# A change to a kernel

A Trainium2 kernel in raw Bass. Each change is traced through the code before it is run; then its result is given, and at the end why.

## The inputs

From the reference program:

~~~python
D_MODEL = 1024
BATCH = 1
SEQ = 256
DEPTH = 1
DEC_BATCH = 8
DEC_SEQ = 4
PAST_LEN = 2048
PAGE_SIZE = 128
D_MIX = D_MODEL
D_RET = D_MIX // 2
D_MOBA = D_MIX - D_RET
RET_HEADS = 4
RET_DK = D_RET // RET_HEADS
RET_DV = D_RET // RET_HEADS
RET_CHUNK = 128
MOBA_HEADS = 8
MOBA_HD = D_MOBA // MOBA_HEADS
MOBA_BLOCK = 256
MOBA_TOPK = 3
MOBA_Q_BLOCK = 64
N_EXPERTS = 32
TOP_K = 4
D_FF = D_MODEL
SWIGLU_LIMIT = 7.0
SWIGLU_ALPHA = 1.702
ROPE_BASE = 10000.0
EPS = 1e-5
D_IN = 4 * D_RET + 3 * D_MOBA
SPLIT_POINTS = (D_RET, 2 * D_RET, 3 * D_RET, 4 * D_RET, 4 * D_RET + D_MOBA, 4 * D_RET + 2 * D_MOBA)
NEG = -1e30
kernel_name = 'hymba_retention_moba_moe_step'
_drawn_inputs = setup_inputs
def setup_inputs(seed: int = 0) -> dict:
    key = jax.random.key(seed)
    ks = jax.random.split(key, 18)
    f32 = jnp.float32
    n_pages = PAST_LEN // PAGE_SIZE
    n_used = DEC_BATCH * n_pages
    n_phys = n_used + n_used // 4
    def nrm(k, shape, s):
        return jax.random.normal(k, shape, f32) * s
    return {
        'x_prompt': nrm(ks[0], (BATCH, SEQ, D_MODEL), 1.0),
        'x_sample': nrm(ks[1], (DEC_BATCH, DEC_SEQ, D_MODEL), 1.0),
        'cache_k': nrm(ks[2], (DEPTH, n_phys, PAGE_SIZE, MOBA_HEADS, MOBA_HD), 1.0),
        'cache_v': nrm(ks[3], (DEPTH, n_phys, PAGE_SIZE, MOBA_HEADS, MOBA_HD), 1.0),
        'state_ret': nrm(ks[4], (DEPTH, DEC_BATCH, RET_HEADS, RET_DK, RET_DV), 0.3),
        'page_table': jax.random.permutation(ks[5], n_phys)[:n_used].reshape(DEC_BATCH, n_pages).astype(jnp.int32),
        'norm1_g': 1.0 + nrm(ks[6], (DEPTH, D_MODEL), 0.02),
        'w_in': nrm(ks[7], (DEPTH, D_MODEL, D_IN), D_MODEL ** -0.5),
        'ret_norm_g': 1.0 + nrm(ks[8], (DEPTH, D_RET), 0.02),
        'w_out': nrm(ks[9], (DEPTH, D_MIX, D_MODEL), D_MIX ** -0.5),
        'norm2_g': 1.0 + nrm(ks[10], (DEPTH, D_MODEL), 0.02),
        'router_w': nrm(ks[11], (DEPTH, D_MODEL, N_EXPERTS), D_MODEL ** -0.5),
        'router_b': nrm(ks[12], (DEPTH, N_EXPERTS), 0.01),
        'w_gate_up': nrm(ks[13], (DEPTH, N_EXPERTS, D_MODEL, 2 * D_FF), D_MODEL ** -0.5),
        'b_gate_up': nrm(ks[14], (DEPTH, N_EXPERTS, 2 * D_FF), 0.01),
        'w_down': nrm(ks[15], (DEPTH, N_EXPERTS, D_FF, D_MODEL), D_FF ** -0.5),
        'b_down': nrm(ks[16], (DEPTH, N_EXPERTS, D_MODEL), 0.01),
        'final_norm_g': 1.0 + nrm(ks[17], (D_MODEL,), 0.02),
    }
def setup_inputs(seed=0):
    import zlib
    import numpy as np
    out = dict(_drawn_inputs(seed))
    spreads = {}
    factors = {'b_gate_up': 8.0, 'b_down': 8.0, 'final_norm_g': 2.853}
    for name, (base, spread) in spreads.items():
        noise = np.random.default_rng([zlib.crc32(name.encode()), seed]).standard_normal(out[name].shape)
        drawn = base * np.exp(spread * noise) if base else spread * noise
        out[name] = __import__('jax').numpy.asarray(drawn.astype(out[name].dtype))
    for name, factor in factors.items():
        out[name] = (out[name] * factor).astype(out[name].dtype)
    return out
~~~

## The kernel

This version passes the check below. Parts that the changes do not touch are left out, as marked.

~~~python
from contextlib import ExitStack
import numpy as np
import concourse.bass as bass
from concourse import mybir
F32 = mybir.dt.float32
I32 = mybir.dt.int32
U32 = mybir.dt.uint32
ALU = mybir.AluOpType
ACT = mybir.ActivationFunctionType
AXX = mybir.AxisListType.X
P = 128
D = 1024
KC = D // P
LP = 256
NS = 32
SEQS = 8
PAGES = 16
TILES = 3
TOK = LP + NS
COLS = (P, P, NS)
# ... lines 21 to 28 left out
EPS = 1e-5
RH = 4
MH = 8
SCALE = 64 ** -0.5
# ... lines 33 to 38 left out
GAMMA = [1.0 - 2.0 ** (-5 - h) for h in range(RH)]
def shape_constants():
    parts = []
    def put(name, a):
        full = np.zeros((P, a.shape[1]), np.float32)
# ... lines 44 to 49 stand in the diff
    ang = [(p.astype(np.float32)[:, None] * inv[None]).astype(np.float32) for p in pos]
    for name, f in (("cos", np.cos), ("sin", np.sin)):
        t = np.zeros((P, TILES * half), np.float32)
        for n, a in enumerate(ang):
            t[: len(a), n * half:(n + 1) * half] = f(a.astype(np.float64))
        put(name, t)
    lg = np.log1p(-np.exp2(-5.0 - np.arange(RH)))
    n = np.arange(P)
    rel = n[None, :] - n[:, None]
    decay = [np.where(rel >= 0, np.exp(np.maximum(rel, 0) * g), 0.0) * KSCALE for g in lg]
    put("decay", np.concatenate(decay, 1))
    seq, step = np.arange(NS) // 4, np.arange(NS) % 4
    same = seq[:, None] == seq[None, :]
    srel = step[None, :] - step[:, None]
    put("decay_s", np.concatenate(
        [np.where(same & (srel >= 0), np.exp(np.maximum(srel, 0) * g), 0.0) * KSCALE for g in lg], 1))
    qd = np.zeros((P, TILES * RH))
    kd = np.zeros((P, TILES * RH))
    for t in range(TILES):
        m, chunk = (n, P) if t < 2 else (step, 4)
        qd[: len(m), t * RH:(t + 1) * RH] = np.exp((m[:, None] + 1.0) * lg)
        kd[: len(m), t * RH:(t + 1) * RH] = np.exp((chunk - 1.0 - m[:, None]) * lg) * KSCALE
    put("q_dec", qd)
    put("k_dec", kd)
    put("causal", np.where(n[None, :] <= n[:, None], 0.0, NEG))
    own = np.full((P, 2, NS), NEG)
    for g in range(2):
        for r in range(P):
            s, i = 4 * g + r // 32, r % 4
            own[r, g, 4 * s:4 * s + i + 1] = 0.0
    put("own_mask", own.reshape(P, -1))
    put("seq_mask", (seq[:, None] == np.arange(SEQS)[None]) * 1.0)
    valid = np.ones((P, TILES))
# ... lines 83 to 89 stand in the diff
    put("ones", np.ones((P, P)))
    table, at = {"late": (first_late, 0)}, 0
    for name, a in parts:
        table[name] = (at, a.shape[1])
        at += a.shape[1]
    return table, np.ascontiguousarray(np.concatenate([a for _, a in parts], 1))
class Ring:
    def __init__(self, banks, full, empty):
        self.banks, self.full, self.empty, self.n, self.base = banks, full, empty, 0, 0
    def bank(self):
        return self.banks[self.n % 2]
# ... lines 101 to 103 left out
    def filled(self, instruction):
        instruction.then_inc(self.full, 1)
        self.n += 1
        return self.n
    def wait_full(self, eng):
        eng.wait_ge(self.full, self.base + (self.n + 1))
    def emptied(self, instruction):
        instruction.then_inc(self.empty, 1)
        self.n += 1
        return self.n
# ... lines 114 to 118 left out
def build_kernel(nc, t, table, outs):
    with ExitStack() as ctx:
        def sem(name):
            return ctx.enter_context(nc.semaphore(name))
        ncols = table["late"][0]
        late_cols = sum(c for _, c in table.values()) - ncols
        WORDS = 53176
        arena = ctx.enter_context(nc.sbuf_tensor("arena", [P, WORDS], F32))
        psum = ctx.enter_context(nc.psum_tensor("psum", [P, 8, 512], F32))
        def at(start, *dims):
            flat = arena[:, start:start + int(np.prod(dims))]
            if len(dims) == 1:
                return flat
            names = "abcd"[:len(dims)]
            return flat.rearrange(f"p ({' '.join(names)}) -> p {' '.join(names)}",
                                  **dict(zip(names, dims)))
# ... lines 135 to 137 left out
        DN = 16384
        dn = at(DN, KC, D)
        kt_sb = at(DN, 2, 4, 4, P)
        x_sb = at(DN + 4096, TILES, D)
        pt_prompt = at(DN, 24, P)
        s_prompt = at(DN + 4096, 24, P)
        rot_q = at(DN, TILES, RH, P)
        rot_k = at(DN + 1536, TILES, RH, P)
        rq_t = at(DN + 3072, RH, TOK)
        rk_t = at(DN + 4224, RH, TOK)
        k_dec = at(DN + 5376, TILES, RH, P)
# ... lines 149 to 151 left out
        consts = at(C0, ncols)
        def const(name):
            a, n = table[name]
            return consts[:, a:a + n]
        ident = const("ident")
        cur = C0 + ncols
        gain = at(cur, 20); cur += 20
        gain_in = at(cur, P); cur += P
        stat = at(cur, 64); cur += 64
# ... lines 161 to 163 left out
        page_sb = at(cur, SEQS * PAGES)[0:1].bitcast(I32); cur += SEQS * PAGES
# ... lines 165 to 167 left out
        HT = cur; cur += 2304
        h_t = at(HT, KC, TOK)
        Z = cur; cur += 4608
        z = at(Z, 3, TILES, 512)
# ... lines 172 to 178 left out
        MX = cur; cur += 2304
        mix_t = at(MX, KC, TOK)
# ... lines 181 to 185 left out
        tmp = at(Q, TILES, RH, P)
# ... lines 187 to 189 left out
        qdm = at(HT, RH, SEQS, 36)
        qdm_flat = at(HT, RH, 288)
        qd_t = at(HT + 1152, RH, P)
        st2 = at(HT + 1664, RH, P)
        v_blk = at(SR, SEQS, P)
        y = at(SR, TILES, D)
        f_gain = at(SR + 3072, D)
        h2_t = at(HT, KC, TOK)
        hn = at(Z, TILES, D)
        out2 = at(Z + 3072, D)
        xt = at(KV, KC, P)
        x_nat = at(KV + 1024, D)
# ... lines 202 to 206 left out
        sel = at(KV + 4608, TILES, 2, SLOTS)
        selg = at(KV + 4992, TILES, 2, SLOTS)
        sgt = at(KV + 5376, TILES * P)
        esel = at(KV + 5760, 2, SLOTS)
        bgu = at(KV + 5888, F2)
        assert KV + 5888 + F2 <= HT
        y_out = hn
        lg = at(Q, TILES, E)
        top_v = at(Q + 96, TILES, 8)
        top_i = at(Q + 120, TILES, 8).bitcast(U32)
        top_f = at(Q + 144, TILES, 4)
        top_w = at(Q + 156, TILES, 4)
        hot = at(Q + 168, TILES, 4, E)
        hotw = at(Q + 552, TILES, 4, E)
        picked = at(Q + 936, TILES, E)
# ... lines 222 to 225 left out
        before = at(Q + 1114, 2, 64)
# ... lines 227 to 231 left out
        picked_off = at(Q + 2594, TILES, E)
        late = at(Q + 3328 - late_cols, late_cols)
        assert Q + 3328 - late_cols >= Q + 2690
        def late_const(name):
            a, n = table[name]
            return late[:, a - ncols:a - ncols + n]
        iota, earlier, ones = late_const("iota"), late_const("earlier"), late_const("ones")
        rw = at(C0 + table["cos"][0], KC, E)
        rb = at(C0 + table["cos"][0] + KC * E, E)
        assert (KC + 1) * E <= table["cos"][1] + table["sin"][1]
        rankm = at(MX + 288, TILES, E + 2)
        gates = at(MX + 390, TILES, E + 2)
        x_p = t["x_prompt"][0].rearrange("(t p) d -> p t d", p=P)
        x_s = t["x_sample"].rearrange("s i d -> (s i) d")
        w_in = t["w_in"][0].rearrange("(k p) e -> p k e", p=P)
        w_out = t["w_out"][0].rearrange("(k p) e -> p k e", p=P)
        w_gu = t["w_gate_up"][0]
        w_dn = t["w_down"][0]
        ck = t["cache_k"][0].rearrange("n p h d -> n p (h d)")
        cv = t["cache_v"][0].rearrange("n p h d -> n p (h d)")
        n_phys = ck.shape[0]
# ... lines 253 to 267 stand in the diff
        v_used, o_norm = sem("v_used"), sem("o_norm")
        p_bias, p_exp, p_probs = map(sem, ("p_bias", "p_exp", "p_probs"))
        mvs_ready, mk_stored, mv_stored = map(sem, ("mvs_ready", "mk_stored", "mv_stored"))
        rot_done, kdec_ready, qdec_ready, vblk_ready = map(sem, (
            "rot_done", "kdec_ready", "qdec_ready", "vblk_ready"))
        state_new, state_stored, st2_ready = map(sem, ("state_new", "state_stored", "st2_ready"))
        sig_ready, var_ready, std_ready, ret_ready = map(sem, (
            "sig_ready", "var_ready", "std_ready", "ret_ready"))
        wo_full, y_zero, y_ready, y_std, y_rstd, hn_ready = map(sem, (
            "wo_full", "y_zero", "y_ready", "y_std", "y_rstd", "hn_ready"))
        lg_full, d4_ready, e4_ready, gates_ready, rank_full = map(sem, (
            "lg_full", "d4_ready", "e4_ready", "gates_ready", "rank_full"))
        gt_full, rank_ready, moe_zero = map(sem, ("gt_full", "rank_ready", "moe_zero"))
        over_ready, work_ready = sem("over_ready"), sem("work_ready")
        gu_in = [sem(f"gu_in{i}") for i in range(KC)]
        dn_in = [sem(f"dn_in{i}") for i in range(4)]
        gu_used, dn_used, u_read, esel_ready = map(sem, (
            "gu_used", "dn_used", "u_read", "esel_ready"))
        glu_ready, sigm_ready, a_ready, at_full, at_ready, out_ready = map(sem, (
            "glu_ready", "sigm_ready", "a_ready", "at_full", "at_ready", "out_ready"))
        comb_full, comb_added, sgt_full, sgt_ready = map(sem, (
            "comb_full", "comb_added", "sgt_full", "sgt_ready"))
        lin_ready, selg_eq, qdm_zero = sem("lin_ready"), sem("selg_eq"), sem("qdm_zero")
        sel_ready, selg_ready, x_full, xnat_ready, xt_full, xt_ready = map(sem, (
            "sel_ready", "selg_ready", "x_full", "xnat_ready", "xt_full", "xt_ready"))
        picked_ready = sem("picked_ready")
        sq_ready, f_rstd, yo_ready, stored = map(sem, ("sq_ready", "f_rstd", "yo_ready", "stored"))
# ... lines 295 to 303 left out
        def _(pe):
            A = Ring((0, 1), a_full, a_empty)
            V = Ring((2, 3), d_full, d_empty)
            mm, tr = nc.tensor.matmul, nc.tensor.transpose
            def transposes(ring, blocks, rows=P):
                ring.wait_empty(pe)
                b = ring.bank()
# ... lines 311 to 316 left out
            def project(b):
# ... lines 318 to 321 left out
                for tile, ring in ((0, A), (1, V)):
                    ring.wait_empty(pe)
                    for k in range(KC):
                        last = mm(psum[:, ring.bank(), :], lhs[:, k, tile * P:(tile + 1) * P],
# ... lines 326 to 329 left out
                for k in range(KC):
                    for j in range(4):
                        last = mm(psum[NS * j:NS * (j + 1), ring.bank(), 0:P],
# ... lines 333 to 335 left out
                mark[f"block{b}"] = (ring.full, ring.n)
# ... lines 337 to 341 left out
            def z_transposes(slot, sample_ring, before=()):
                got = []
                for tile, ring in ((0, A), (1, V), (2, sample_ring)):
                    r = COLS[tile]
                    n = transposes(ring, [z[0:r, slot, tile, c * P:(c + 1) * P] for c in range(4)], r)
                    got.append((ring, n))
                return got
            pe.sem_inc(qk_done, 2)
            pe.sem_inc(s_evac, 1)
            pe.sem_inc(u_read, 1)
            pe.wait_ge(consts_in, 16)
# ... lines 353 to 362 stand in the diff
            mq = project(0)
            mk = project(1)
            evacuated(mq)
            mqt = z_transposes(0, A)
            evacuated(mk)
# ... lines 368 to 370 left out
            pe.wait_ge(qblk_ready, 1)
# ... lines 372 to 412 left out
            def own_transposes(g):
                pe.wait_ge(own_probs, g + 1)
                V.wait_empty(pe)
                return V.filled(tr(psum[0:NS, V.bank(), 0:P], own_s[:, g, :], ident))
# ... lines 417 to 440 left out
            for u in range(6):
                V.wait_empty(pe)
                heads = HEADS0[4 * u:4 * u + 4] if u < 2 else HEADS1[2 * (u - 2):2 * (u - 2) + 2]
                for n, h in enumerate(heads):
                    r = 64 * (h % 2)
                    tile, w = (0, P) if u < 2 else (1, LP)
                    last = mm(psum[:, V.bank(), n * w:(n + 1) * w],
# ... lines 448 to 462 left out
            for half, ring in ((0, A), (1, V)):
                ring.wait_empty(pe)
                b = ring.bank()
# ... lines 466 to 477 left out
            mark["prompt_o"] = [(A.full, A.n), (V.full, V.n)]
# ... lines 479 to 489 left out
            for src, sample_ring in ((rot_q, A), (rot_k, V)):
                for tile, ring in ((0, A), (1, V), (2, sample_ring)):
                    r = COLS[tile]
# ... lines 493 to 615 left out
            pe.wait_ge(router_in, 32)
# ... lines 617 to 646 left out
            def combine(m):
                pe.wait_ge(sgt_ready, m + 1)
                pe.wait_ge(out_ready, m * 2 + 1)
                for u in range(6):
# ... lines 651 to 653 left out
                    w = COLS[tile]
# ... lines 655 to 657 left out
            def pair(n, ahead):
                pe.wait_ge(xt_ready, n + (1 if ahead else 2))
                pe.wait_ge(esel_ready, n + (1 if ahead else 2))
                for e in range(2):
                    pe.wait_ge(u_read, n * 2 + (e + 1))
                    lhs = slice(SLOTS * e, SLOTS * (e + 1))
# ... lines 664 to 714 left out
            pe.sem_inc(out_ready, 1)
            pe.sem_inc(sgt_full, 1)
# ... lines 717 to 730 left out
        def _(act):
            A = Ring((0, 1), a_full, a_empty)
            chain = [0]
            def link(ins):
                chain[0] += 1
                ins.then_inc(act_step, 1)
                act.wait_ge(act_step, chain[0])
            def copy(out, in_, scale=1.0):
                return nc.scalar.activation(out, in_, ACT.Copy, scale=scale)
            def evacuate(out, rows=P, width=512):
                A.wait_full(act)
                A.emptied(copy(out, psum[0:rows, A.bank(), 0:width]))
            def evacuate_sample(out):
                A.wait_full(act)
                for j in range(4):
                    ins = copy(out[:, P * j:P * (j + 1)], psum[NS * j:NS * (j + 1), A.bank(), 0:P])
                A.emptied(ins)
            def evacuate_scaled(dst, w, tile, chunks, gains):
                A.wait_full(act)
                for n, k in enumerate(chunks):
                    ins = copy(dst[:, k, tile * P:tile * P + w],
                               psum[:, A.bank(), n * w:(n + 1) * w], scale=gains[:, k:k + 1])
                A.emptied(ins)
            def evacuate_t(dst, tile):
                w = COLS[tile]
                A.wait_full(act)
                A.emptied(copy(dst[:, 0:4, tile * P:tile * P + w],
# ... lines 758 to 787 stand in the diff
                    A.loop(i * 8)
                    for j in range(4):
                        for s in range(2):
                            if s == 0:
                                act.wait_ge(qk_done, i * 4 + (16 * g + j + 1))
                            evacuate(kt_sb[:, j % 2, s].rearrange("p c t -> p (c t)"))
                    act.wait_ge(qk_done, i * 4 + (16 * g + 4 + 2))
                    copy(s_raw[:, g, bass.ds(i * 512, 512)], psum[:, 4, :]).then_inc(s_evac, 1)
                A.leave(4, 8)
            def probabilities(g):
                act.wait_ge(soft_bias, g + 1)
                for b in range(8):
                    s = s_raw[:, g, 256 * b:256 * (b + 1)]
                    ins = nc.scalar.activation(s, s, ACT.Exp, bias=sm[:, g, 24 + b:25 + b],
                                               scale=SCALE, accum_out=sm[:, g, 40 + b:41 + b])
                ins.then_inc(probs_ready, 1)
                nc.scalar.activation(own_s[:, g, :], own_s[:, g, :], ACT.Exp,
                                     bias=sm[:, g, 32:33], scale=SCALE,
                                     accum_out=sm[:, g, 48:49]).then_inc(own_probs, 1)
            def evacuate_pt(v):
                if v >= 2:
# ... lines 809 to 815 stand in the diff
                ins = nc.scalar.activation(s_prompt[:, b, :], s_prompt[:, b, :], ACT.Exp,
                                           bias=pm[:, 16 + b:17 + b], scale=SCALE,
                                           accum_out=pm[:, 32 + b:33 + b])
            for h in range(MH):
                s = s_prompt[:, 8 + 2 * h:10 + 2 * h, :]
                ins = nc.scalar.activation(s, s, ACT.Exp, bias=pm[:, 24 + h:25 + h], scale=SCALE,
                                           accum_out=pm[:, 40 + h:41 + h])
# ... lines 823 to 829 stand in the diff
                evacuate(pt_prompt[:, 4 * u:4 * u + 4, :].rearrange("p b t -> p (b t)"))
            probabilities(1)
            A.wait_full(act)
            A.emptied(copy(mix_t[:, 4:6, 0:LP], psum[:, A.bank(), :].rearrange("p (c w) -> p c w", c=2)))
# ... lines 834 to 843 stand in the diff
            evacuate_t(rk_t, 0)
            evacuate(qd_t.rearrange("p h t -> p (h t)"))
            evacuate_pt(5)
            evacuate(st1.rearrange("p h t -> p (h t)"))
            act.wait_ge(qdec_ready, 1)
            act.wait_ge(kdec_ready, 1)
            def evacuate_retention(tile):
                evacuate(ret_o[0:COLS[tile], tile].rearrange("p h d -> p (h d)"), rows=COLS[tile])
# ... lines 852 to 859 left out
            nc.scalar.activation(stat[:, 36:48], stat[:, 24:36], ACT.Sqrt, scale=1.0 / P,
                                 bias=const("eps")).then_inc(std_ready, 1)
# ... lines 862 to 864 left out
            def root(n, tile):
                act.wait_ge(y_ready, n + 1)
                link(nc.scalar.activation(x_nat, y[:, tile, :], ACT.Square,
                                          accum_out=stat[:, 9 + tile:10 + tile]))
                nc.scalar.activation(stat[:, 12 + tile:13 + tile], stat[:, 9 + tile:10 + tile], ACT.Sqrt,
                                     scale=1.0 / D, bias=const("eps")).then_inc(y_std, 1)
            def scaled(n, tile):
                act.wait_ge(y_rstd, n + 1)
                copy(hn[:, tile, :], y[:, tile, :], scale=stat[:, 15 + tile:16 + tile])\
# ... lines 874 to 888 left out
            def gathered(n):
                act.wait_ge(x_full, n + 1)
                copy(x_nat.rearrange("p (a b) -> p a b", a=2), psum[:, 3:5, :]).then_inc(xnat_ready, 1)
            def gathered_t(n):
                act.wait_ge(xt_full, n + 1)
                for k in range(KC):
                    ins = copy(xt[:, k, :], psum[:, 6 + k // 4, P * (k % 4):P * (k % 4 + 1)],
                               scale=gain[:, 8 + k:9 + k])
                ins.then_inc(xt_ready, 1)
            def pair(n, ahead):
                for e in range(2):
                    act.wait_ge(glu_ready, n * 2 + (e + 1))
                    nc.scalar.activation(sg_sb, g_sb, ACT.Sigmoid, scale=ALPHA).then_inc(sigm_ready, 1)
                    if e == 0:
                        act.wait_ge(sgt_full, n + 2)
                        copy(sgt, psum[:, 7, 0:TILES * P]).then_inc(sgt_ready, 1)
# ... lines 905 to 907 left out
                    copy(at_sb.rearrange("p q t -> p (q t)"), psum[:, 5, :]).then_inc(at_ready, 1)
# ... lines 909 to 911 left out
                    for g in range(2):
                        ins = copy(out2[64 * e:64 * (e + 1), 512 * g:512 * (g + 1)],
                                   psum[64 * g:64 * (g + 1), 2, :])
                    ins.then_inc(out_ready, 1)
# ... lines 916 to 927 left out
            for tile in range(3):
                act.wait_ge(comb_added, more * 6 + (6 * PAIRS + 2 * (tile + 1)))
                link(nc.scalar.activation(x_nat, y[:, tile, :], ACT.Square,
                                          accum_out=stat[:, 50 + tile:51 + tile]))
                nc.scalar.activation(stat[:, 53 + tile:54 + tile], stat[:, 50 + tile:51 + tile], ACT.Sqrt,
                                     scale=1.0 / D, bias=const("eps")).then_inc(sq_ready, 1)
        @block.vector
        def _(dve):
# ... lines 936 to 938 left out
            def link(ins):
                chain[0] += 1
                ins.then_inc(dve_step, 1)
                dve.wait_ge(dve_step, chain[0])
            def evacuate(out, rows=P, width=512):
                V.wait_full(dve)
                V.emptied(v.tensor_copy(out, psum[0:rows, V.bank(), 0:width]))
            def evacuate_sample(out):
                V.wait_full(dve)
                for j in range(4):
                    ins = v.tensor_copy(out[:, P * j:P * (j + 1)], psum[NS * j:NS * (j + 1), V.bank(), 0:P])
                V.emptied(ins)
            def evacuate_scaled(dst, w, tile, chunks, gains):
                V.wait_full(dve)
                for n, k in enumerate(chunks):
                    ins = v.tensor_scalar(dst[:, k, tile * P:tile * P + w],
                                          psum[:, V.bank(), n * w:(n + 1) * w],
                                          gains[:, k:k + 1], None, ALU.mult)
                V.emptied(ins)
            def evacuate_t(dst, tile):
                w = COLS[tile]
                V.wait_full(dve)
# ... lines 961 to 979 stand in the diff
                with dve.Fori(0, 4) as i:
                    V.loop(i * 8)
                    for j in range(4):
                        for s in range(2, 4):
                            if s == 2:
                                dve.wait_ge(qk_done, i * 4 + (16 * g + j + 1))
                            evacuate(kt_sb[:, j % 2, s].rearrange("p c t -> p (c t)"))
                V.leave(4, 8)
            def choose(g):
# ... lines 989 to 991 left out
                gate, peak, bias = w[:, 0:8], w[:, 8:16], w[:, 24:32]
# ... lines 993 to 999 left out
                link(v.tensor_tensor(eq, eq, const("before8").rearrange("p (j i) -> p j i", j=8), ALU.mult))
                link(v.tensor_tensor(gt, gt, eq, ALU.add))
                link(v.reduce_sum(w[:, 16:24], gt, axis=AXX))
                link(v.tensor_scalar(bias, w[:, 16:24], 2.5, NEG, ALU.is_gt, ALU.mult))
                link(v.tensor_tensor(peak, peak, bias, ALU.add))
# ... lines 1005 to 1007 left out
                link(v.tensor_scalar(w[:, 32:33], w[:, 33:34], -SCALE, None, ALU.mult))
                v.tensor_scalar(bias, bias, w[:, 32:33], None, ALU.add).then_inc(soft_bias, 1)
            def normalise(g):
# ... lines 1011 to 1013 left out
                link(v.reciprocal(w[:, 50:51], w[:, 49:50]))
                dve.wait_ge(v_used, 16 * (g + 1))
                v.tensor_scalar(o_sb[g], psum[:, 6 + g, :], w[:, 50:51], None, ALU.mult).then_inc(o_norm, 1)
            def heads_to_mix(g):
                V.wait_full(dve)
                ps = psum[:, V.bank(), :].rearrange("p (c s h i) -> p c s h i", c=4, s=4, h=MH)
                for c in range(4):
                    for u in range(2):
                        dst = mix_t[64 * u:64 * (u + 1), 4 + c, LP + 16 * g:LP + 16 * (g + 1)]
                        ins = v.tensor_copy(dst.rearrange("p (s i) -> p s i", s=4),
                                            ps[64 * u:64 * (u + 1), c, :, 2 * c + u, :])
                V.emptied(ins)
# ... lines 1026 to 1032 stand in the diff
            for u in range(6):
                V.wait_full(dve)
                if u < 2:
                    ins = v.tensor_tensor(s_prompt[:, 4 * u:4 * u + 4, :],
                                          psum[:, V.bank(), :].rearrange("p (b t) -> p b t", b=4),
                                          causal.unsqueeze(1).broadcast_to([P, 4, P]), ALU.add)
                else:
                    h = 2 * (u - 2)
                    dst = s_prompt[:, 8 + 2 * h:12 + 2 * h, :].rearrange("p (h b) t -> p h b t", h=2)
                    src = psum[:, V.bank(), :].rearrange("p (h b t) -> p h b t", h=2, b=2)
                    v.tensor_copy(dst[:, :, 0, :], src[:, :, 0, :])
                    ins = v.tensor_tensor(dst[:, :, 1, :], src[:, :, 1, :],
                                          causal.unsqueeze(1).broadcast_to([P, 2, P]), ALU.add)
                n = V.emptied(ins)
            dve.wait_ge(d_empty, n)
            v.reduce_max(pm[:, 0:8], s_prompt[:, 0:8, :], axis=AXX)
# ... lines 1049 to 1055 stand in the diff
                            pm[:, 48:56].unsqueeze(2).broadcast_to([P, 8, P]), ALU.mult)
            s1 = s_prompt[:, 8:24, :].rearrange("p (h b) t -> p h (b t)", h=8)
            v.tensor_tensor(s1, s1, pm[:, 56:64].unsqueeze(2).broadcast_to([P, 8, LP]), ALU.mult)\
                .then_inc(p_probs, 1)
            for u in range(1, 6, 2):
                evacuate(pt_prompt[:, 4 * u:4 * u + 4, :].rearrange("p b t -> p (b t)"))
            choose(1)
            V.wait_full(dve)
            V.emptied(v.tensor_copy(mix_t[:, 6:8, 0:LP],
# ... lines 1065 to 1075 stand in the diff
            evacuate_t(rk_t, 1)
            evacuate_t(rk_t, 2)
            dve.wait_ge(qdm_zero, 1)
            V.wait_full(dve)
            V.emptied(v.tensor_copy(
                qdm[:, :, :, 0:4],
                psum[:, V.bank(), 0:P].rearrange("p (h s i) -> p h s i", h=RH, s=SEQS)))
            for tile in range(2):
                V.wait_full(dve)
                V.emptied(v.tensor_tensor(sc_p[:, tile].rearrange("p h t -> p (h t)"), psum[:, V.bank(), :],
                                          const("decay"), ALU.mult))
            V.wait_full(dve)
            V.emptied(v.tensor_tensor(sc_s[0:NS].rearrange("p h t -> p (h t)"), psum[0:NS, V.bank(), 0:P],
                                      const("decay_s")[0:NS], ALU.mult))
            V.wait_full(dve)
            dve.wait_ge(*mark["st1"])
            for h in range(RH):
                ins = v.scalar_tensor_tensor(st2[:, h, :], st1[:, h, :], GAMMA[h] ** P,
                                             psum[:, V.bank(), h * P:(h + 1) * P], ALU.mult, ALU.add)
            dve.wait_ge(d_empty, V.emptied(ins))
            dve.sem_inc(st2_ready, 1)
            def new_states(h):
                for half in range(2):
                    V.wait_full(dve)
                    s = state[:, 4 * half:4 * half + 4, h, :]
                    V.emptied(v.scalar_tensor_tensor(
                        s, s, GAMMA[h] ** 4, psum[:, V.bank(), :].rearrange("p (s d) -> p s d", s=4),
                        ALU.mult, ALU.add))
# ... lines 1104 to 1110 left out
            link(v.tensor_scalar(red, red, 1.0 / P, None, ALU.mult))
            link(v.tensor_tensor(ro, ro, red.unsqueeze(2).broadcast_to([P, 12, P]), ALU.subtract))
            link(v.tensor_tensor(tm, ro, ro, ALU.mult))
            link(v.reduce_sum(stat[:, 24:36], tm, axis=AXX))
            dve.sem_inc(var_ready, 1)
# ... lines 1116 to 1118 left out
            link(v.tensor_tensor(sg, sg, zg, ALU.mult))
            link(v.tensor_tensor(ro, ro, sg, ALU.mult))
            dve.wait_ge(std_ready, 1)
            link(v.reciprocal(red, stat[:, 36:48]))
            v.tensor_tensor(tm, ro, red.unsqueeze(2).broadcast_to([P, 12, P]), ALU.mult)\
# ... lines 1124 to 1127 left out
            dve.sem_inc(state_new, 1)
# ... lines 1129 to 1132 left out
            lo, hi = slice(0, 512), slice(512, D)
            def inverse(n, tile):
                dve.wait_ge(y_std, n + 1)
                v.reciprocal(stat[:, 15 + tile:16 + tile], stat[:, 12 + tile:13 + tile]).then_inc(y_rstd, 1)
# ... lines 1137 to 1154 left out
            def one_hot(n, slots, first, gated):
                dst = selg if gated else sel
                wide = [P, TILES, 2, SLOTS]
# ... lines 1158 to 1165 left out
                v.tensor_tensor(dst, dst, w, ALU.mult).then_inc(selg_ready, 1)
            dve.wait_ge(moe_zero, 1)
            dve.wait_ge(router_in, 32)
            dve.wait_ge(late_in, 16)
            for tile in (0, 2, 1):
                w = COLS[tile]
# ... lines 1172 to 1179 left out
                ins = v.reduce_sum(picked[:, tile, :], hot[:, tile].rearrange("p k e -> p e k"), axis=AXX)
                if tile == 2:
                    link(ins)
                    ins = v.tensor_scalar(picked[:, tile, :], picked[:, tile, :],
                                          const("valid")[:, 2:3], None, ALU.mult)
                ins.then_inc(picked_ready, 1)
            v.tensor_tensor(top_w, top_v[:, :, 0:4], top_v[:, :, 0:1].broadcast_to([P, TILES, 4]),
                            ALU.subtract).then_inc(d4_ready, 1)
            dve.wait_ge(picked_ready, 3)
            link(v.tensor_scalar(picked_off, picked, -BIG, BIG, ALU.mult, ALU.add))
# ... lines 1190 to 1198 left out
            valid = const("valid").unsqueeze(2).broadcast_to([P, TILES, E])
            dve.wait_ge(e4_ready, 1)
            link(v.reduce_sum(stat[:, 56:59], top_w, axis=AXX))
            link(v.reciprocal(stat[:, 59:62], stat[:, 56:59]))
            link(v.tensor_tensor(top_w, top_w, stat[:, 59:62].unsqueeze(2).broadcast_to([P, TILES, 4]), ALU.mult))
            link(v.tensor_tensor(hotw12, hot12,
                                 top_w.rearrange("p t k -> p (t k)").unsqueeze(2).broadcast_to([P, 12, E]),
                                 ALU.mult))
            link(v.reduce_sum(gates[:, :, 0:E], hotw.rearrange("p t k e -> p t e k"), axis=AXX))
            v.tensor_tensor(gates[:, :, 0:E], gates[:, :, 0:E], valid, ALU.mult).then_inc(gates_ready, 1)
# ... lines 1209 to 1218 left out
            def pair(n, ahead):
                for e in range(2):
# ... lines 1221 to 1229 left out
                    v.scalar_tensor_tensor(l_sb, l_sb, 1.0, g_sb, ALU.add, ALU.mult)\
# ... lines 1231 to 1233 left out
                    v.tensor_tensor(a_sb, l_sb, sg_sb, ALU.mult).then_inc(a_ready, 1)
# ... lines 1235 to 1238 left out
            def added(n, units=range(6)):
                for i in units:
                    tile, half = i // 2, i % 2
                    w = COLS[tile]
# ... lines 1243 to 1246 left out
            v.tensor_copy(sgt[0:E, :], psum[0:E, 2, 0:TILES * P]).then_inc(sgt_ready, 1)
# ... lines 1248 to 1255 left out
            with dve.If(more > 0):
# ... lines 1257 to 1269 left out
                for m, what in enumerate((pair_of[0:1, :], r1)):
# ... lines 1271 to 1273 left out
                    link(v.tensor_tensor(w1, w1, f1.unsqueeze(1).broadcast_to([1, EXTRA, 64]), ALU.mult))
                    link(v.tensor_tensor(w1, w1, what.unsqueeze(1).broadcast_to([1, EXTRA, 64]), ALU.mult))
# ... lines 1276 to 1292 left out
            def final_norm(tile):
                w = COLS[tile]
                dve.wait_ge(sq_ready, tile + 1)
                r = stat[:, 53 + tile:54 + tile]
                v.reciprocal(r, r).then_inc(f_rstd, 1)
                dve.wait_ge(f_rstd, tile + 1)
                v.scalar_tensor_tensor(y_out[0:w, tile, :], y[0:w, tile, :], r[0:w], f_gain[0:w, :],
                                       ALU.mult, ALU.mult).then_inc(yo_ready, 1)
# ... lines 1301 to 1307 left out
        def _(pool):
            g_ = nc.gpsimd
            chain = [0]
            def link(ins):
                chain[0] += 1
# ... lines 1313 to 1318 stand in the diff
            wait_all(pool, mark["mq_t"])
            for c in range(4):
                for u in range(2):
                    h = 2 * c + u
                    ins = g_.tensor_copy(q_blk[64 * u:64 * (u + 1), :, c, 4 * h:4 * h + 4],
                                         mq_t[64 * u:64 * (u + 1), c, LP:TOK].rearrange("p (s i) -> p s i", s=SEQS))
            ins.then_inc(qblk_ready, 1)
            def store(prompt, sampled, slot, done):
                pool.dma_start(prompt[0, 0].rearrange("(t p) h d -> p t (h d)", p=P),
                               z[:, slot, 0:2, :]).then_inc(done, 16)
                pool.dma_start(sampled[0].rearrange("s i h d -> (s i) (h d)"),
                               z[0:NS, slot, 2, :]).then_inc(done, 16)
            wait_all(pool, mark["z1"])
            store(outs[2], outs[5], 1, mk_stored)
            wait_all(pool, mark["z2"])
            g_.tensor_copy(mv_s[0:NS, :], z[0:NS, 2, 2, :]).then_inc(mvs_ready, 1)
# ... lines 1335 to 1340 stand in the diff
                wait_all(pool, waits)
                src = z[:, slot].rearrange("p t (h d) -> p t h d", h=RH)
                x1, x2 = src[:, :, :, 0:64], src[:, :, :, 64:128]
                o1, o2 = dst[:, :, :, 0:64], dst[:, :, :, 64:128]
                g_.tensor_tensor(t1, x2, sin, ALU.mult)
                g_.tensor_tensor(o1, x1, cos, ALU.mult)
                g_.tensor_tensor(t2, x1, sin, ALU.mult)
                link(g_.tensor_tensor(o2, x2, cos, ALU.mult))
                g_.tensor_tensor(o1, o1, t1, ALU.subtract)
                link(g_.tensor_tensor(o2, o2, t2, ALU.add))
                pool.sem_inc(rot_done, 1)
            qd = const("q_dec").rearrange("p (t h) -> p t h", t=TILES)
            kd = const("k_dec").rearrange("p (t h) -> p t h", t=TILES)
            g_.tensor_tensor(q_dec, rot_q[:, 1:3], qd[:, 1:3].unsqueeze(3).broadcast_to([P, 2, RH, P]),
                             ALU.mult).then_inc(qdec_ready, 1)
            g_.tensor_tensor(k_dec, rot_k, kd.unsqueeze(3).broadcast_to([P, TILES, RH, P]),
                             ALU.mult).then_inc(kdec_ready, 1)
            pool.wait_ge(*mark["block6"])
            link(g_.memset(qdm_flat.rearrange("p a b -> p (a b)"), 0.0))
            pool.sem_inc(qdm_zero, 1)
            pool.wait_ge(*mark["pt3"])
            wait_all(pool, mark["z5"])
            for h in range(RH):
                if h:
                    pool.wait_ge(*mark[f"vblk{h - 1}"])
                g_.tensor_tensor(v_blk[0:NS],
                                 z[0:NS, 2, 2, h * P:(h + 1) * P].unsqueeze(1).broadcast_to([NS, SEQS, P]),
                                 const("seq_mask")[0:NS].unsqueeze(2).broadcast_to([NS, SEQS, P]),
                                 ALU.mult).then_inc(vblk_ready, 1)
# ... lines 1370 to 1376 left out
            pool.sem_inc(y_zero, 1)
# ... lines 1378 to 1381 left out
            link(g_.memset(out2, 0.0))
            pool.sem_inc(moe_zero, 1)
            pool.wait_ge(*mark["w_out"])
            g_.memset(rankm.rearrange("p a b -> p (a b)"), BIG)
            link(g_.memset(gates.rearrange("p a b -> p (a b)"), 0.0))
# ... lines 1387 to 1399 stand in the diff
                src = w_in[:, :, 512 * BLOCKS[b]:512 * (BLOCKS[b] + 1)] if b < 7 else \
                    w_out[:, :, 512 * (b - 7):512 * (b - 6)]
                sp.dma_start(win[:, b % 3], src).then_inc(win_in[b % 3], 16)
            def load_pages(cache, g, i, wait):
                pages = []
                for s in range(4):
                    row = page_sb[0:1, bass.ds(i * 4 + PAGES * (4 * g + s), 4)]
                    pages.append(nc.values_load_multi_w_load_instructions(
                        row, engines=[sp.engine], min_val=0, max_val=n_phys - 1)[1])
                for j in range(4):
                    wait(j)
                    for s in range(4):
                        sp.dma_start(kv[:, j, s, :], cache[bass.ds(pages[s][j], 1)].rearrange("a p n -> p (a n)"))\
                            .then_inc(kv_in[j], 16)
# ... lines 1414 to 1422 stand in the diff
            load_block(4)
            k_pages(0, 1)
            load_block(5)
            k_pages(0, 2)
            k_pages(0, 3)
            with sp.Fori(0, 4) as i:
                k_pages(1, i)
            for v in range(8):
# ... lines 1431 to 1436 left out
                if v == 0:
                    sp.dma_start(state.rearrange("p s h v -> p (s h) v"),
                                 t["state_ret"][0].rearrange("s h k v -> k (s h) v")).then_inc(state_in, 16)
                    load_block(6)
                if v == 2:
                    load_block(7)
                if v == 4:
                    load_block(8)
# ... lines 1445 to 1456 left out
            sp.dma_start(rw, t["router_w"][0].rearrange("(k p) e -> p k e", p=P)).then_inc(router_in, 16)
            sp.dma_start(rb, t["router_b"][0:1].partition_broadcast(P).rearrange("p a e -> p (a e)"))\
                .then_inc(router_in, 16)
            sp.wait_ge(*mark["pt7"])
            sp.wait_ge(y_zero, 1)
            sp.dma_start(y[:, 0:2, :], x_p).then_inc(y_in, 16)
            sp.dma_start(y[0:NS, 2, :], x_s).then_inc(y_in, 16)
# ... lines 1464 to 1468 left out
            sp.dma_start(late, t["shape_consts"][:, ncols:ncols + late_cols]).then_inc(late_in, 16)
# ... lines 1470 to 1509 left out
_INS = ["x_prompt", "x_sample", "cache_k", "cache_v", "state_ret", "page_table", "norm1_g", "w_in",
# ... lines 1511 to 1514 left out
def kernel(**inputs):
# ... lines 1516 to 1518 left out
    arrays = {name: np.ascontiguousarray(inputs[name]) for name in _INS}
    table, arrays["shape_consts"] = shape_constants()
# ... lines 1521 to 1524 left out
    build_kernel(nc, tensors, table, outs)
    r = _run(nc, [arrays], core_ids=[0])
    return tuple(r.results[0][f"out_{i}"] for i in range(len(_OUTS)))
~~~

## The check

Each version is built for the chip and then run in the instruction-level simulator with its race detector on. The run must end, and the outputs must be finite and agree with the reference within bounds. A version can fail by a data race, a semaphore race, a deadlock, NaN or inf, wrong values, a read of memory that it has not written, or a refusal by the build. The simulator fills memory that was never written with NaN and refuses most reads of bytes that still belong to an earlier tile.

## Change 1, to the kernel above

~~~diff
--- before.py
+++ after.py
@@ -44,6 +44,7 @@
         full[: a.shape[0]] = a
         parts.append((name, full))
     put("ident", np.eye(P))
+    put("eps", np.full((P, 1), EPS))
     half = 64
     inv = (np.float32(10000.0) ** (-np.arange(half, dtype=np.float32) / half)).astype(np.float32)
     pos = [np.arange(P), P + np.arange(P), PAGES * P + np.arange(NS) % 4]
@@ -83,7 +84,6 @@
     valid[NS:, 2] = 0.0
     put("before8", np.tile(np.tril(np.ones((8, 8)), -1).reshape(1, 64), (P, 1)))
     put("valid", valid)
-    put("eps", np.full((P, 1), EPS))
     first_late = sum(a.shape[1] for _, a in parts)
     put("iota", np.tile(np.arange(ROUNDS * SLOTS, dtype=np.float32), (P, 1)))
     put("earlier", np.triu(np.ones((P, P)), 1))
@@ -253,15 +253,16 @@
         BLOCKS = [4, 5, 6, 0, 1, 2, 3]
         SLOT = [0, 1, 2, 0, 1, 2, 0]
         late_in, st2_stored = sem("late_in"), sem("st2_stored")
-        consts_in, x_in, gains_in, pages_in, router_in = map(sem, (
-            "consts_in", "x_in", "gains_in", "pages_in", "router_in"))
+        consts_in, tables_in, gains_in, pages_in, router_in = map(sem, (
+            "consts_in", "tables_in", "gains_in", "pages_in", "router_in"))
+        x_in = [sem(f"x_in{i}") for i in range(TILES)]
         win_in = [sem(f"win_in{i}") for i in range(3)]
         kv_in = [sem(f"kv_in{i}") for i in range(4)]
         state_in, y_in, fg_in, bias_in = map(sem, ("state_in", "y_in", "fg_in", "bias_in"))
         a_full, a_empty, d_full, d_empty = map(sem, ("a_full", "a_empty", "d_full", "d_empty"))
         act_step, dve_step, pool_step = map(sem, ("act_step", "dve_step", "pool_step"))
         zeroed = sem("zeroed")
-        x_rstd, x_scaled, qblk_ready = map(sem, ("x_rstd", "x_scaled", "qblk_ready"))
+        x_rms, x_rstd, x_scaled, qblk_ready = map(sem, ("x_rms", "x_rstd", "x_scaled", "qblk_ready"))
         own_full, own_ready = sem("own_full"), sem("own_ready")
         qk_done, s_evac = sem("qk_done"), sem("s_evac")
         soft_bias, probs_ready, own_probs = map(sem, ("soft_bias", "probs_ready", "own_probs"))
@@ -353,10 +354,10 @@
             pe.wait_ge(gains_in, 48)
             transposes(V, [gain_in[0:20, :]], 20)
             for tile in range(2):
-                pe.wait_ge(x_scaled, tile + 1)
+                pe.wait_ge(x_in[tile], 16)
                 for ring, k0 in ((A, 0), (V, 4)):
                     n = transposes(ring, [x_sb[:, tile, k * P:(k + 1) * P] for k in range(k0, k0 + 4)])
-            pe.wait_ge(x_scaled, 3)
+            pe.wait_ge(x_scaled, 1)
             n_x = transposes(A, [x_sb[0:NS, 2, k * P:(k + 1) * P] for k in range(KC)], NS)
             pe.wait_ge(a_empty, n_x)
             pe.wait_ge(d_empty, V.n)
@@ -758,30 +759,37 @@
                                psum[:, A.bank(), 0:4 * w].rearrange("p (c w) -> p c w", c=4)))
             act.wait_ge(zeroed, 1)
             act.wait_ge(consts_in, 16)
-            act.wait_ge(x_in, 32)
-            for tile in range(3):
+            def square(tile):
                 r = COLS[tile]
-                ins = nc.scalar.activation(at(HT + 1024 * (tile % 2), D)[0:r], x_sb[0:r, tile, :], ACT.Square,
-                                           accum_out=stat[0:r, tile:tile + 1])
-                link(ins)
-            nc.scalar.activation(stat[:, 3:6], stat[:, 0:3], ACT.Sqrt, scale=1.0 / D,
-                                 bias=const("eps")).then_inc(x_rstd, 1)
-            act.wait_ge(x_rstd, 2)
-            for tile in range(3):
-                r = COLS[tile]
-                copy(x_sb[0:r, tile, :], x_sb[0:r, tile, :], scale=stat[0:r, 6 + tile:7 + tile])\
-                    .then_inc(x_scaled, 1)
+                act.wait_ge(x_in[tile], 16)
+                link(nc.scalar.activation(at(MX, D)[0:r], x_sb[0:r, tile, :], ACT.Square,
+                                          accum_out=stat[0:r, tile:tile + 1]))
+            def square_root(tiles):
+                nc.scalar.activation(stat[:, 3 + tiles.start:3 + tiles.stop], stat[:, tiles], ACT.Sqrt,
+                                     scale=1.0 / D, bias=const("eps")).then_inc(x_rms, 1)
+            square(2)
+            square_root(slice(2, 3))
+            act.wait_ge(x_rstd, 1)
+            copy(x_sb[0:NS, 2, :], x_sb[0:NS, 2, :], scale=stat[0:NS, 8:9]).then_inc(x_scaled, 1)
             act.wait_ge(d_empty, 1)
             evacuate_scaled(h_t, P, 0, range(4), gain)
             evacuate_scaled(h_t, P, 1, range(4), gain)
             evacuate_scaled(h_t, NS, 2, range(KC), gain)
-            evacuate(z[:, 0, 0, :])
+            square(0)
+            square(1)
+            square_root(slice(0, 2))
+            act.wait_ge(x_rstd, 2)
+            act.wait_ge(zeroed, 2)
+            def evacuate_block(slot):
+                A.wait_full(act)
+                A.emptied(copy(z[:, slot, 0, :], psum[:, A.bank(), :], scale=stat[:, 6:7]))
+            evacuate_block(0)
             evacuate_sample(z[0:NS, 0, 2, :])
-            evacuate(z[:, 1, 0, :])
+            evacuate_block(1)
             evacuate_t(mq_t, 0)
             evacuate_t(mq_t, 2)
             evacuate_t(mk_t, 0)
-            evacuate(z[:, 2, 0, :])
+            evacuate_block(2)
             evacuate_sample(z[0:NS, 2, 2, :])
             for g in range(2):
                 with act.Fori(0, 4) as i:
@@ -809,7 +817,7 @@
                     act.wait_ge(v_used, 4 * (v - 1))
                 evacuate(pt_sb[:, v % 2, :])
             probabilities(0)
-            evacuate(z[:, 0, 0, :])
+            evacuate_block(0)
             evacuate_pt(0)
             act.wait_ge(p_bias, 1)
             for b in range(MH):
@@ -823,7 +831,7 @@
             ins.then_inc(p_exp, 1)
             evacuate_pt(1)
             act.wait_ge(mk_stored, 32)
-            evacuate(z[:, 1, 0, :])
+            evacuate_block(1)
             evacuate_sample(z[0:NS, 1, 2, :])
             evacuate_pt(2)
             for u in range(0, 6, 2):
@@ -834,10 +842,10 @@
             evacuate_pt(3)
             act.wait_ge(mv_stored, 32)
             act.wait_ge(mvs_ready, 1)
-            evacuate(z[:, 2, 0, :])
+            evacuate_block(2)
             evacuate_pt(4)
             act.wait_ge(rot_done, 1)
-            evacuate(z[:, 0, 0, :])
+            evacuate_block(0)
             evacuate_sample(z[0:NS, 0, 2, :])
             evacuate_t(rq_t, 0)
             evacuate_t(rq_t, 2)
@@ -961,19 +969,28 @@
                 V.emptied(v.tensor_copy(dst[:, 0:4, tile * P:tile * P + w],
                                         psum[:, V.bank(), 0:4 * w].rearrange("p (c w) -> p c w", c=4)))
             evacuate(gain, width=20)
-            dve.wait_ge(x_rstd, 1)
-            v.reciprocal(stat[:, 6:9], stat[:, 3:6]).then_inc(x_rstd, 1)
+            dve.wait_ge(x_rms, 1)
+            v.reciprocal(stat[:, 8:9], stat[:, 5:6]).then_inc(x_rstd, 1)
             dve.wait_ge(d_empty, 1)
             evacuate_scaled(h_t, P, 0, range(4, 8), gain)
             evacuate_scaled(h_t, P, 1, range(4, 8), gain)
-            evacuate(z[:, 0, 1, :])
-            evacuate(z[:, 1, 1, :])
+            dve.wait_ge(x_rms, 2)
+            v.reciprocal(stat[:, 6:8], stat[:, 3:5]).then_inc(x_rstd, 1)
+            dve.wait_ge(x_rstd, 2)
+            dve.wait_ge(zeroed, 2)
+            def evacuate_block(slot):
+                V.wait_full(dve)
+                V.emptied(v.tensor_scalar(z[:, slot, 1, :], psum[:, V.bank(), :], stat[:, 7:8], None,
+                                          ALU.mult))
+            evacuate_block(0)
+            evacuate_block(1)
             evacuate_sample(z[0:NS, 1, 2, :])
             evacuate_t(mq_t, 1)
             evacuate_t(mk_t, 1)
             evacuate_t(mk_t, 2)
-            evacuate(z[:, 2, 1, :])
+            evacuate_block(2)
             dve.wait_ge(own_full, 1)
+            dve.wait_ge(tables_in, 16)
             v.tensor_tensor(own_s.rearrange("p g t -> p (g t)"), psum[:, 5, 0:2 * NS],
                             const("own_mask"), ALU.add).then_inc(own_ready, 1)
             for g in range(2):
@@ -1026,7 +1043,7 @@
             def evacuate_own(g):
                 evacuate(pt_own[0:NS, g, :], rows=NS, width=P)
             choose(0)
-            evacuate(z[:, 0, 1, :])
+            evacuate_block(0)
             evacuate_sample(z[0:NS, 0, 2, :])
             evacuate_own(0)
             causal = const("causal")
@@ -1049,7 +1066,7 @@
             link(v.reduce_max(pm[:, 8:16], s_prompt[:, 8:24, :].rearrange("p (h b) t -> p h (b t)", h=8), axis=AXX))
             v.tensor_scalar(pm[:, 16:32], pm[:, 0:16], -SCALE, None, ALU.mult).then_inc(p_bias, 1)
             dve.wait_ge(mk_stored, 32)
-            evacuate(z[:, 1, 1, :])
+            evacuate_block(1)
             dve.wait_ge(p_exp, 1)
             link(v.reciprocal(pm[:, 48:64], pm[:, 32:48]))
             v.tensor_tensor(s_prompt[:, 0:8, :], s_prompt[:, 0:8, :],
@@ -1065,11 +1082,11 @@
                                     psum[:, V.bank(), :].rearrange("p (c w) -> p c w", c=2)))
             dve.wait_ge(mv_stored, 32)
             dve.wait_ge(mvs_ready, 1)
-            evacuate(z[:, 2, 1, :])
+            evacuate_block(2)
             evacuate_sample(z[0:NS, 2, 2, :])
             evacuate_own(1)
             dve.wait_ge(rot_done, 1)
-            evacuate(z[:, 0, 1, :])
+            evacuate_block(0)
             normalise(0)
             heads_to_mix(0)
             evacuate_t(rq_t, 1)
@@ -1313,6 +1330,7 @@
                 ins.then_inc(pool_step, 1)
                 pool.wait_ge(pool_step, chain[0])
             link(g_.memset(stat, 0.0))
+            pool.sem_inc(zeroed, 1)
             link(g_.memset(z.rearrange("p a b c -> p (a b c)"), 0.0))
             pool.sem_inc(zeroed, 1)
             link(g_.memset(q_blk.rearrange("p a b c -> p (a b c)"), 0.0))
@@ -1335,6 +1353,7 @@
             store(outs[3], outs[6], 2, mv_stored)
             cos, sin = (const(n).rearrange("p (t f) -> p t f", t=TILES).unsqueeze(2)
                         .broadcast_to([P, TILES, RH, 64]) for n in ("cos", "sin"))
+            pool.wait_ge(tables_in, 16)
             wait_all(pool, mark["prompt_o"])
             t1, t2 = tmp[:, :, :, 0:64], tmp[:, :, :, 64:128]
             for slot, dst, waits in ((0, rot_q, mark["z3"]), (1, rot_k, mark["z4"])):
@@ -1387,13 +1406,14 @@
             pool.sem_inc(moe_zero, 1)
         @block.sync
         def _(sp):
-            sp.dma_start(page_sb[:, :], t["page_table"].rearrange("(a s) n -> a (s n)", a=1)).then_inc(pages_in, 16)
-            sp.dma_start(x_sb[:, 0:2, :], x_p).then_inc(x_in, 16)
-            sp.dma_start(x_sb[0:NS, 2, :], x_s).then_inc(x_in, 16)
-            sp.dma_start(consts, t["shape_consts"][:, 0:ncols]).then_inc(consts_in, 16)
+            head = table["eps"][0] + 1
+            sp.dma_start(consts[:, 0:head], t["shape_consts"][:, 0:head]).then_inc(consts_in, 16)
+            sp.dma_start(x_sb[0:NS, 2, :], x_s).then_inc(x_in[2], 16)
+            sp.dma_start(x_sb[:, 0, :], x_p[:, 0, :]).then_inc(x_in[0], 16)
             sp.dma_start(gain_in[0:8, :], t["norm1_g"][0].rearrange("(k p) -> k p", p=P)).then_inc(gains_in, 16)
             sp.dma_start(gain_in[8:16, :], t["norm2_g"][0].rearrange("(k p) -> k p", p=P)).then_inc(gains_in, 16)
             sp.dma_start(gain_in[16:20, :], t["ret_norm_g"][0].rearrange("(k p) -> k p", p=P)).then_inc(gains_in, 16)
+            sp.dma_start(x_sb[:, 1, :], x_p[:, 1, :]).then_inc(x_in[1], 16)
             def load_block(b):
                 if b >= 3:
                     sp.wait_ge(*mark[f"block{b - 3}"])
@@ -1414,9 +1434,11 @@
             def k_pages(g, i):
                 load_pages(ck, g, i, lambda j: sp.wait_ge(
                     d_full, i * 8 + (mark["k_base"] + 32 * g + 2 * j - 6)))
+            load_block(0)
+            sp.dma_start(page_sb[:, :], t["page_table"].rearrange("(a s) n -> a (s n)", a=1)).then_inc(pages_in, 16)
+            load_block(1)
+            sp.dma_start(consts[:, head:], t["shape_consts"][:, head:ncols]).then_inc(tables_in, 16)
             sp.wait_ge(pages_in, 16)
-            load_block(0)
-            load_block(1)
             load_pages(ck, 0, 0, lambda j: None)
             load_block(2)
             load_block(3)
~~~

### Trace

**Step 1: the diff in order.**
- Constants: `eps` moves from after `valid` to just after `ident`, so it sits at column 128.
- Semaphores: `x_in` becomes three; `tables_in` and `x_rms` are new.
- PE: transposes of tiles 0 and 1 wait on `x_in[tile]`; the sample tile waits on `x_scaled` 1.
- ACT: `square`, `square_root` and `evacuate_block` are new; scratch moves from HT to MX; only the sample tile is scaled in `x_sb`. Blocks in tile 0 are scaled by `stat[:, 6:7]`.
- DVE: two reciprocals; blocks in tile 1 are scaled by `stat[:, 7:8]`; waits on `zeroed` 2 and `tables_in` are added.
- Pool: an extra `zeroed` increment after the `stat` memset; a `tables_in` wait before the rotations.
- SP: constants load in two DMAs, x in three; pages move after `load_block(0)`.

**Step 2: constant layout.** `ident` takes columns 0 to 127 and `eps` column 128, so `head = table["eps"][0] + 1` is 129. The first DMA fills `consts[:, 0:129]` from the same source columns, the second fills 129 to `ncols`, with equal widths. Moving `eps` leaves `first_late` unchanged, since both positions precede it. `cos` and `sin` stay adjacent, so `rw` and `rb` need 288 of 384 words and still fit.

**Step 3: who reads the later constants?** PE's printed reads use `ident`; ACT's use `eps`. Both follow `consts_in` 16. The first DVE reader is `own_mask`, directly after `dve.wait_ge(tables_in, 16)`; `before8`, `causal`, `decay` and `valid` come later on DVE. Pool builds the `cos`/`sin` patterns as Python objects, then executes `pool.wait_ge(tables_in, 16)` before the first multiply. `q_dec`, `k_dec` and `seq_mask` follow it. SP issues the tables DMA before any wait of its own, so these waits can be met.

**Step 4: `zeroed`.** Pool's `link` waits for the `stat` memset before the first `sem_inc`, and for the z memset before the second. The total is 2, one engine raising it in order. ACT's `wait_ge(zeroed, 1)` now promises only `stat`, which is all it touches until blocks. Its first z write follows `act.wait_ge(zeroed, 2)`. DVE's first z write follows its own `dve.wait_ge(zeroed, 2)`. The zero rows of z tile 2 therefore survive without a write race.

**Step 5: the start-up handshake by hand.** PE transposes gain (V fill 1, bank 2), tile 0 (A 1 in bank 0, V 2 in bank 3), tile 1 (A 2 in bank 1, V 3 in bank 2 after gain is emptied). ACT meanwhile runs `square(2)` into `stat[0:32, 2:3]`, waits through `link`, then writes `stat[:, 5:6]` and raises `x_rms` to 1. DVE empties gain first, which needs only `gains_in` and `consts_in`, then takes the reciprocal into `stat[:, 8:9]`, giving `x_rstd` 1. ACT scales the sample rows and raises `x_scaled` to 1. Could the sample transpose block? It needs A fill 1 emptied; ACT reaches that evacuation after `x_scaled` and `d_empty` 1, neither depending on the sample transpose. No cycle appears.

**Step 6: second round.** ACT empties three A fills, squares tiles 0 and 1, takes the root into `stat[:, 3:5]`, and `x_rms` becomes 2. DVE, after V fills 2 and 3, writes `stat[:, 6:8]`, and `x_rstd` becomes 2. Both engines wait for `x_rstd` 2 before scaling. PE may already fill A and V with block 0; it then waits on the rings, and neither ACT nor DVE waits on PE between. `x_rms` 2 cannot arrive before `x_rstd` 1 was consumed by ACT, so each wait has its own increment. DVE's explicit wait on its own reciprocal covers the same-engine read hazard the Trainium skill describes on its VectorE page.

**Step 7: unwritten rows of `stat`?** The accumulator writes 32 rows of column 2, while the root reads 128. The memset supplies zero, so the rest become sqrt(eps), finite and invertible. Columns 0 and 1 are written in all rows.

**Step 8: scratch at MX.** `at(MX, D)` uses 1024 of 2304 words. Could Pool's `q_blk` memset lie there? Its definition is left out, but it holds 8·4·32 = 1024 words, and with `mq_t` and `mk_t` at 1152 each the sum is 3328, which matches the Q region's end at `Q + 3328`. The other early writers are SP into window, kv, constants, x, gain and pages, and Pool into `stat` and z. Successive squares are separated by `link`. Later DVE writes to `mix_t` follow `x_rms` 2, which is raised after all three squares completed.

**Step 9: `x_sb` lifetime.** `kt_sb` covers DN to DN+4096 and `x_sb` begins at DN+4096, so K evacuation does not touch it. `s_prompt` overwrites it from DVE, after `x_rms` 2 and after PE's transposes were emptied. The in-place sample scaling is read by PE only after `x_scaled`; PE reads of tiles 0 and 1 alongside ACT's are reads only.

**Step 10: is the mathematics kept?** For prompt tiles, `h_t` holds x times gain, unscaled; the token is the partition of the projected output, so the per-partition factor commutes with the product. Column 6 belongs to tile 0, column 7 to tile 1; the sample tile is already scaled by column 8. ACT's block sequence is slots 0, 1, 2, 0, 1, 2, 0, and DVE's is the same: seven of seven against `SLOT`. `mq_t` and `mk_t` come from transposes of z, already scaled. The residual `y` loads x afresh from DRAM.

**Step 11: do columns 6 and 7 survive to block 6?** Printed writers before then use columns 0 to 8 only. `red` is defined in left-out lines; its use follows `ret_o`, which ACT evacuates after its last block, and DVE's own last block precedes it. `root` writes 9 onward.

**Step 12: operands and order on SP.** A scale taken from a `[P, 1]` column is the form `evacuate_scaled` uses on both engines, with one PSUM input. `values_load` still follows `sp.wait_ge(pages_in, 16)`. Each x DMA has its own semaphore, so completion order among DMAs does not matter.

**Step 13: weighing.** No fault was found. The riskiest access is the post-projection scale; `wait_ge(x_rstd, 2)` on both engines closes it. The next is the MX scratch, closed by the `x_rms` chain and the Q size sum. The forecast is that the version passes.

Verdict before the run: it passes the check (chance of passing: 90 in 100).

### Result

The version passed the check.

## Why change 1 passed

A near version failed with a semaphore race:

~~~text
SemaphoreRace: SP (I-3514) increments semaphore 102:consts_in from 16 to 32 and is not ordered after Activation (I-2098)'s wait for it >= 16, which can be met by SP (I-3504) (incremented it to 16) and also by this update: on hardware the wait may pass after either.
~~~

From that version to this one:

~~~diff
--- before.py
+++ after.py
@@ -254,6 +254,6 @@
         SLOT = [0, 1, 2, 0, 1, 2, 0]
         late_in, st2_stored = sem("late_in"), sem("st2_stored")
-        consts_in, gains_in, pages_in, router_in = map(sem, (
-            "consts_in", "gains_in", "pages_in", "router_in"))
+        consts_in, tables_in, gains_in, pages_in, router_in = map(sem, (
+            "consts_in", "tables_in", "gains_in", "pages_in", "router_in"))
         x_in = [sem(f"x_in{i}") for i in range(TILES)]
         win_in = [sem(f"win_in{i}") for i in range(3)]
@@ -991,5 +991,5 @@
             evacuate_block(2)
             dve.wait_ge(own_full, 1)
-            dve.wait_ge(consts_in, 32)
+            dve.wait_ge(tables_in, 16)
             v.tensor_tensor(own_s.rearrange("p g t -> p (g t)"), psum[:, 5, 0:2 * NS],
                             const("own_mask"), ALU.add).then_inc(own_ready, 1)
@@ -1354,5 +1354,5 @@
             cos, sin = (const(n).rearrange("p (t f) -> p t f", t=TILES).unsqueeze(2)
                         .broadcast_to([P, TILES, RH, 64]) for n in ("cos", "sin"))
-            pool.wait_ge(consts_in, 32)
+            pool.wait_ge(tables_in, 16)
             wait_all(pool, mark["prompt_o"])
             t1, t2 = tmp[:, :, :, 0:64], tmp[:, :, :, 64:128]
@@ -1438,5 +1438,5 @@
             sp.dma_start(page_sb[:, :], t["page_table"].rearrange("(a s) n -> a (s n)", a=1)).then_inc(pages_in, 16)
             load_block(1)
-            sp.dma_start(consts[:, head:], t["shape_consts"][:, head:ncols]).then_inc(consts_in, 16)
+            sp.dma_start(consts[:, head:], t["shape_consts"][:, head:ncols]).then_inc(tables_in, 16)
             sp.wait_ge(pages_in, 16)
             load_pages(ck, 0, 0, lambda j: None)
~~~

The riskiest change is the split of one constants load into two DMAs that SP issues with no wait between them. ACT, after `act.wait_ge(consts_in, 16)`, needs the first piece: the `eps` column used as the Sqrt bias. PE needs `ident` from the same piece.

The version holds because the second piece signals elsewhere: `sp.dma_start(consts[:, head:], ...).then_inc(tables_in, 16)`. Its readers wait on that name: DVE before `const("own_mask")`, Pool before the `cos`/`sin` multiplies. `consts_in` therefore gets one increment of 16, and 16 can mean only that `consts[:, 0:head]` has landed.

The near version put both pieces on `consts_in`. The message says SP I-3514 raised it from 16 to 32 without being ordered after Activation I-2098's wait for 16, which I-3504 or I-3514 could meet. I-3504 is likely the head load and I-3514 the tail load. Waiting for 32 on DVE and Pool was no help to the wait for 16.

The rule comes from the message. The Trainium skill's DMA page agrees: two DMAs in flight on one semaphore can fill its count before the earlier one has landed. `zeroed` also reaches 2 with a wait at 1, but there one engine, Pool, raises it in order with its own `sem_inc`s. The near version on a chip is not run.

The trace in hindsight. The forecast was right. Steps 2 and 3 come nearest: they follow both pieces and show each late reader behind `tables_in`. They do not ask what a shared `consts_in` would do; step 12 gives the separate-semaphore argument for the x DMAs alone.

Step 4, "which is all it touches until blocks", is false: ACT also writes the MX scratch, `x_sb` and `h_t`; of the two buffers behind `zeroed`, `stat` is the one it touches. Step 11, "use columns 0 to 8 only", is false: `g_.memset(stat, 0.0)` writes all 64, though before columns 6 and 7 are filled. Step 8's list of "the other early writers" is incomplete: DVE also writes `gain`, `h_t` and `stat`, and ACT writes `h_t`, between the first square and the last, though none of these lies in MX.

Step 8 infers `q_blk` and the Q region from left-out definitions, and step 11 leaves `red` open. The pass settles these doubts in the simulator.

To carry over. When one DMA load is split into pieces that different engines await at different times, check that each awaited piece has its own semaphore, or that the second increment is ordered after the first increment or after every wait on the first.
